# A change to a kernel

A Trainium2 kernel in Tile for eight cores. Each change is traced through the code before it is run; then its result is given, and at the end why.

## The inputs

From the reference program:

~~~python
D_MODEL = 1024
BATCH = 1
SEQ = 2048
DEPTH = 1
CHUNK = 64
D_MIX = D_MODEL
D_LRU = D_MIX // 2
D_ATTN = D_MIX - D_LRU
HEAD_DIM = 64
N_ATTN_HEADS = D_ATTN // HEAD_DIM
LRU_BLOCKS = 8
LRU_BLOCK_W = D_LRU // LRU_BLOCKS
CONV_W = 4
LRU_C = 8.0
Q_BLOCK = 128
N_IN = 2 * D_LRU + 4 * D_ATTN + N_ATTN_HEADS
DEEPNORM_ALPHA = (2.0 * DEPTH) ** 0.25
DEEPNORM_BETA = (8.0 * DEPTH) ** -0.25
LN_EPS = 1e-5
NEG_INF = -1e30
kernel_name = "hymba_rglru_fox_adaln_deepnorm"
_first_inputs = setup_float32
_narrow_inputs = setup_float32
~~~

The reference program's inputs, by name, type and shape, before any split over the cores:

~~~text
x: bfloat16 [1, 2048, 1024]
c: bfloat16 [1, 1024]
w_ada: bfloat16 [1, 1024, 3072]
b_ada: bfloat16 [1, 3072]
w_in: bfloat16 [1, 1024, 3080]
b_fgate: bfloat16 [1, 8]
conv_w: bfloat16 [1, 4, 512]
conv_b: bfloat16 [1, 512]
w_gate_a: bfloat16 [1, 8, 64, 64]
b_gate_a: bfloat16 [1, 512]
w_gate_x: bfloat16 [1, 8, 64, 64]
b_gate_x: bfloat16 [1, 512]
lru_lambda: bfloat16 [1, 512]
norm_lru: bfloat16 [1, 512]
norm_attn: bfloat16 [1, 512]
w_out: bfloat16 [1, 1024, 1024]
ln_gain: bfloat16 [1, 1024]
ln_bias: bfloat16 [1, 1024]
~~~

## The kernel

This version passes the check below.

~~~python
import contextlib
import math
from concourse import mybir, bass
from concourse.libnrt import PhysicalAddress, get_dma_mask_from_physical, logical_to_physical_core_id
AF = mybir.ActivationFunctionType
OP = mybir.AluOpType
AX = mybir.AxisListType
ET = mybir.EngineType
ALL = ("core_a", "core_b", "hbm")
NEG = -1e30
ALPHA = 2.0 ** 0.25
EPS = 1e-5
def input_shard_spec():
    return {
        "x": (None, ALL, None),
        "w_ada": (None, None, ALL),
        "b_ada": (None, ALL),
        "conv_w": (None, None, ALL),
        "conv_b": (None, ALL),
        "w_gate_a": (None, ALL, None, None),
        "b_gate_a": (None, ALL),
        "w_gate_x": (None, ALL, None, None),
        "b_gate_x": (None, ALL),
        "lru_lambda": (None, ALL),
        "norm_lru": (None, ALL),
        "norm_attn": (None, ALL),
    }
def kernel(tc, ins, outs):
    nc = tc.nc
    bf = mybir.dt.bfloat16
    f32 = mybir.dt.float32
    out = outs[0]
    G = [list(range(8))]
    V, S, P, T = nc.vector, nc.scalar, nc.gpsimd, nc.tensor
    with (
        tc.sbuf_pool(name="big", bufs=1) as big,
        tc.sbuf_pool(name="work", bufs=2) as work,
        tc.psum_pool(name="ps", bufs=2) as ps,
    ):
        every = [big.tile([128, 8, 8, 64], bf, name=f"every{j}") for j in range(4)]
        modall = big.tile([128, 8, 3], f32, name="modall")
        lfc = big.tile([128, 8, 2], f32, name="lfc")
        rml = big.tile([128, 8, 66], f32, name="rml")
        rma = [big.tile([64, 8, 128], bf, name=f"rma{t}") for t in range(2)]
        rsa = [big.tile([128, 8, 1], f32, name=f"rsa{t}") for t in range(2)]
        gath = [big.tile([128, 8, 1024], bf, name=f"gath{t}") for t in range(2)]
        def build(cc, order):
            s_ev, s_mod, s_lf, s_l, s_a, s_s, s_g = (
                cc.sems[0:4], cc.sems[4], cc.sems[5], cc.sems[6], cc.sems[7:9], cc.sems[9:11], cc.sems[11:16])
            def bcast(dst, src, sem, **kw):
                inc = cc.remote_dma_broadcast_einops(dst, src, remote_sem=sem, **kw)
                cc.wait_inc(sem, inc, acquire=[dst])
            S.preload_act_table_set("silu_and_others")
            cst = big.tile([8, 128], bf, name="cst")
            nc.sync.dma_start(out=cst[:], in_=ins["c"][0].rearrange("(k p) -> k p", k=8))
            xt = [big.tile([128, 1024], bf, name=f"xt{t}") for t in range(2)]
            nc.sync.dma_start(out=xt[0][:], in_=ins["x"][0, 0:128, :])
            wada = work.tile([128, 8, 384], bf, name="wada", tag="E", bufs=1)
            nc.sync.dma_start(out=wada[:], in_=ins["w_ada"][0].rearrange("(k p) n -> p k n", k=8))
            badas = big.tile([1, 384], bf, name="badas")
            nc.sync.dma_start(out=badas[:], in_=ins["b_ada"][:, :])
            nc.sync.dma_start(out=xt[1][:], in_=ins["x"][0, 128:256, :])
            pid = nc.sync.partition_id()
            wr = [big.tile([128, 8, 2, 64], bf, name=f"wr{m}") for m in range(3)]
            def load_w(m):
                for g in range(2):
                    src = ins["w_in"][0, :, bass.ds(pid * 64 + 512 * (2 * m + g), 64)]
                    nc.sync.dma_start(out=wr[m][:, :, g, :], in_=src.rearrange("(k p) f -> p k f", k=8))
            load_w(1)
            load_w(0)
            ident = big.tile([128, 128], bf, name="ident")
            P.memset(ident[:], 0.0)
            P.affine_select(out=ident[:], in_=ident[:], compare_op=OP.not_equal, fill=1.0, base=0,
                            pattern=[[-1, 128]], channel_multiplier=1)
            mhalf = big.tile([128, 8], f32, name="mhalf")
            P.memset(mhalf[:], -0.5)
            warm = big.tile([128, 512], bf, name="warm")
            V.memset(warm[:], 0.5)
            onesb = big.tile([128, 128], bf, name="onesb")
            V.memset(onesb[:], 1.0)
            onesf = big.tile([128, 128], f32, name="onesf")
            V.memset(onesf[:], 1.0)
            tiny = big.tile([128, 1], f32, name="tiny")
            V.memset(tiny[:], 1e-37)
            lnh = big.tile([128, 1], f32, name="lnh")
            V.memset(lnh[:], math.log(0.5))
            eps = big.tile([128, 1], f32, name="eps")
            V.memset(eps[:], EPS)
            zerob = big.tile([128, 128], bf, name="zerob")
            V.memset(zerob[:], 0.0)
            bones = big.tile([128, 2], bf, name="bones")
            V.memset(bones[:], 0.0)
            V.memset(bones[0:64, 0:1], 1.0)
            V.memset(bones[64:128, 1:2], 1.0)
            mones = big.tile([3, 128], bf, name="mones")
            V.memset(mones[:], -1.0)
            identf = big.tile([128, 128], f32, name="identf")
            P.tensor_copy(identf[:], ident[:])
            wf = big.tile([128, 8, 8], bf, name="wf")
            def keep_warm(n):
                pw = ps.tile([128, 2, 512], f32, name="pw", tag="w")
                for i in range(n):
                    T.matmul(pw[:, i % 2, :], onesb[:], warm[:], start=True, stop=True)
            cact = work.tile([8, 128], bf, name="cact")
            S.activation(cact[:], cst[:], AF.Silu)
            pc = ps.tile([128, 512], f32, name="pc", tag="pv")
            T.transpose(pc[:, 0:4].bitcast(bf), cact[:], ident[0:8, 0:8])
            cT = big.tile([128, 8], bf, name="cT")
            V.tensor_copy(cT[:], pc[:, 0:4].bitcast(bf))
            keep_warm(2)
            rs_, ag_ = [], []
            def ln_stats(t):
                st = work.tile([128, 2, 6], f32, name="st")
                for hh in range(2):
                    V.bn_stats(st[:, hh, :], xt[t][:, 512 * hh:512 * hh + 512])
                ag = work.tile([128, 2], f32, name="ag")
                V.bn_aggr(ag[:], st[:].rearrange("p a b -> p (a b)"))
                ve = work.tile([128, 1], f32, name="ve")
                V.tensor_scalar(ve[:], ag[:, 1:2], EPS, None, OP.add)
                rs = work.tile([128, 1], f32, name="rs")
                P.tensor_tensor(rs[:], ve[:], mhalf[:, 0:1], OP.pow)
                rs_.append(rs)
                ag_.append(ag)
            mine = [big.tile([128, 2, 8, 64], bf, name=f"mine{t}") for t in range(2)]
            def ln_apply(t):
                return ln_flip(ln_norm(t))
            def ln_norm(t):
                xh = work.tile([128, 1024], bf, name="xh", tag="xh", bufs=3)
                V.tensor_scalar(xh[:], xt[t][:], ag_[t][:, 0:1], rs_[t][:], OP.subtract, OP.mult)
                return xh
            def ln_flip(xh):
                pTs = []
                for kh in range(2):
                    pT = ps.tile([128, 2, 512], f32, name="pT", tag="w")[:, 0, :]
                    pTb = pT[:, 0:256].bitcast(bf).rearrange("p (k t) -> p k t", k=4)
                    for k in range(4):
                        kt = 4 * kh + k
                        T.transpose(pTb[:, k, :], xh[:, 128 * kt:128 * kt + 128], ident[:])
                    pTs.append(pTb.rearrange("p k (j t) -> p j k t", j=2))
                return pTs
            def ln_evac(t, pTs):
                V.tensor_copy(mine[t][:, :, 0:4, :], pTs[0])
                S.copy(mine[t][:, :, 4:8, :], pTs[1])
            def gather(t):
                for j in range(2):
                    bcast(every[2 * t + j][:], mine[t][:, j], s_ev[2 * t + j], repeat="R p k t -> S p R k t")
            ln_stats(0)
            pT0 = ln_apply(0)
            pm = ps.tile([128, 512], f32, name="pm", tag="pv")
            for i in range(3):
                for k in range(8):
                    T.matmul(pm[:, i:i + 1], wada[:, k, 128 * i:128 * i + 128], cT[:, k:k + 1],
                             start=(k == 0), stop=False)
                T.matmul(pm[:, i:i + 1], badas[:, 128 * i:128 * i + 128], onesb[0:1, 0:1],
                         start=False, stop=True)
            modc = big.tile([128, 3], f32, name="modc")
            V.tensor_copy(modc[:], pm[:, 0:3])
            keep_warm(8)
            bcast(modall[:], modc[:], s_mod, repeat="R p f -> S p R f")
            mod = modall[:].rearrange("p r i -> p (r i)")
            ln_evac(0, pT0)
            gather(0)
            P.memset(wf[:, 0, 0:1], 0.0)
            P.memset(wr[2][:, 0, 0, 0:1], 0.0)
            nc.sync.dma_start(out=wf[:], in_=ins["w_in"][0, :, 3072:3080].rearrange("(k p) f -> p k f", k=8))
            load_w(2)
            ln_stats(1)
            scl = big.tile([128, 8], f32, name="scl")
            V.tensor_scalar(scl[:], mod[:, 8:16], 1.0, None, OP.add)
            shb = big.tile([128, 8], bf, name="shb")
            V.tensor_copy(shb[:], mod[:, 0:8])
            wm = [big.tile([128, 8, 128], bf, name=f"wm{m}") for m in range(3)]
            bcol = big.tile([128, 3], f32, name="bcol")
            def modulate(m):
                for k in range(8):
                    V.tensor_scalar(wm[m][:, k, :], wr[m][:, k].rearrange("p g f -> p (g f)"), scl[:, k:k + 1], None,
                                    OP.mult)
            def wbias(m):
                pb = ps.tile([128, 512], f32, name="pb", tag="pv")
                for k in range(8):
                    T.matmul(pb[:, 0:1], wr[m][:, k].rearrange("p g f -> p (g f)"),
                             shb[:, k:k + 1], start=(k == 0), stop=(k == 7))
                V.tensor_copy(bcol[:, m:m + 1], pb[:, 0:1])
            qa = big.tile([128, 2048], bf, name="qa")
            ka = big.tile([128, 2048], bf, name="ka")
            xrB = big.tile([128, 1027], bf, name="xrB")
            sz = big.tile([128, 1024], bf, name="sz")
            vza = big.tile([128, 2048], bf, name="vza")
            def tok(ap, j):
                return ap.rearrange("p (r j t) -> p r j t", j=4, t=64)[:, :, j, :]
            def inproj_steps(j, m):
                pj = ps.tile([128, 512], f32, name="pj", **(dict(tag="s") if m < 2 else dict(tag="pv")))
                for k in range(8):
                    T.matmul(pj[:], wm[m][:, k, :], every[j][:, :, k, :], start=(k == 0), stop=(k == 7))
                    if k % 2 and k < 7:
                        yield
                pv3 = pj[:].rearrange("p (r t) -> p r t", r=8)
                if m == 0:
                    for h in range(2):
                        sl = slice(64 * h, 64 * h + 64)
                        V.tensor_scalar(tok(xrB[sl, 3:1027], j), pv3[0:64, 4 * h:4 * h + 4, :], bcol[0:64, 0:1], None,
                                        OP.add)
                    for h in range(2):
                        sl = slice(64 * h, 64 * h + 64)
                        S.activation(tok(sz[sl, :], j), pv3[64:128, 4 * h:4 * h + 4, :], AF.Silu,
                                     bias=bcol[64:128, 0:1])
                elif m == 1:
                    V.tensor_scalar(tok(qa[0:64, :], j), pv3[0:64], bcol[0:64, 1:2], 0.125, OP.add, OP.mult)
                    V.tensor_scalar(tok(ka[0:64, :], j), pv3[64:128], bcol[64:128, 1:2], None, OP.add)
                else:
                    S.activation(tok(vza[0:64, :], j), pv3[0:64], AF.Identity, bias=bcol[0:64, 2:3])
                    S.activation(tok(vza[64:128, :], j), pv3[64:128], AF.Silu, bias=bcol[64:128, 2:3])
            def inproj(j, m):
                for _ in inproj_steps(j, m):
                    pass
            modulate(1)
            wbias(1)
            xh1 = ln_norm(1)
            first = inproj_steps(0, 1)
            for _ in range(3):
                next(first)
            pT1 = ln_flip(xh1)
            ln_evac(1, pT1)
            next(first, None)
            gather(1)
            modulate(0)
            wbias(0)
            inproj(1, 1)
            triU = big.tile([128, 128], f32, name="triU")
            P.affine_select(out=triU[:], in_=onesf[:], compare_op=OP.is_ge, fill=0.0, base=0,
                            pattern=[[1, 128]], channel_multiplier=-1)
            maskqk = big.tile([128, 128], bf, name="maskqk")
            P.affine_select(out=maskqk[:], in_=zerob[:], compare_op=OP.is_ge, fill=NEG, base=0,
                            pattern=[[-1, 128]], channel_multiplier=1)
            maskkq = big.tile([128, 128], bf, name="maskkq")
            P.affine_select(out=maskkq[:], in_=zerob[:], compare_op=OP.is_ge, fill=NEG, base=0,
                            pattern=[[1, 128]], channel_multiplier=-1)
            wga = big.tile([128, 128], bf, name="wga")
            wgx = big.tile([128, 128], bf, name="wgx")
            P.memset(wga[:], 0.0)
            P.memset(wgx[:], 0.0)
            P.memset(qa[64:128, :], 0.0)
            P.memset(ka[64:128, :], 1.0)
            P.memset(xrB[0:64, 0:3], 0.0)
            bfg = big.tile([128, 8], bf, name="bfg")
            nc.sync.dma_start(out=bfg[:], in_=ins["b_fgate"][0].partition_broadcast(128))
            prow = big.tile([10, 2, 64], bf, name="prow")
            nc.sync.dma_start(out=prow[0:4, 0, :], in_=ins["conv_w"][0])
            for i, n in enumerate(["conv_b", "b_gate_a", "b_gate_x", "lru_lambda", "norm_lru", "norm_attn"]):
                nc.sync.dma_start(out=prow[4 + i:5 + i, 0, :], in_=ins[n][:, :])
            for h in range(2):
                sl = slice(64 * h, 64 * h + 64)
                nc.sync.dma_start(out=wga[sl, sl], in_=ins["w_gate_a"][0, 0])
                nc.sync.dma_start(out=wgx[sl, sl], in_=ins["w_gate_x"][0, 0])
            nc.sync.dma_start(out=qa[64:67, :], in_=mones[:].unsqueeze(1).to_broadcast([3, 16, 128]))
            P.tensor_copy(prow[:, 1, :], prow[:, 0, :])
            wfm = big.tile([128, 8, 8], bf, name="wfm")
            V.tensor_tensor(wfm[:], wf[:], scl[:].unsqueeze(2).to_broadcast([128, 8, 8]), OP.mult)
            inproj(0, 0)
            lfo = big.tile([128, 8, 2], f32, name="lfo")
            pf = ps.tile([128, 512], f32, name="pf", tag="pv")
            for k in range(8):
                T.matmul(pf[:, 16:24], shb[:, k:k + 1].to_broadcast([128, 128]), wf[:, k, :],
                         start=(k == 0), stop=(k == 7), skip_group_check=True)
            for t in range(2):
                for j in range(2):
                    for k in range(8):
                        T.matmul(pf[64 * j:64 * j + 64, 8 * t:8 * t + 8], mine[t][:, j, k, :], wfm[:, k, :],
                                 start=(k == 0), stop=(k == 7), skip_group_check=True)
            fz = work.tile([128, 2, 8], f32, name="fz")
            bff = work.tile([128, 8], f32, name="bff")
            V.tensor_tensor(bff[:], pf[:, 16:24], bfg[:], OP.add)
            V.tensor_tensor(fz[:], pf[:, 0:16].rearrange("p (t h) -> p t h", t=2),
                            bff[:].unsqueeze(1).to_broadcast([128, 2, 8]), OP.add)
            fab = work.tile([128, 2, 8], f32, name="fab")
            V.scalar_tensor_tensor(fab[:], fz[:], -1.0, fz[:], OP.mult, OP.max)
            S.preload_act_table_set("natural_log_exp_and_others")
            S.activation(fab[:], fab[:], AF.Exp, scale=-1.0)
            S.activation(fab[:], fab[:], AF.Ln, bias=1.0)
            V.scalar_tensor_tensor(lfo[:].rearrange("p h t -> p t h"), fz[:], 0.0, fab[:], OP.min, OP.subtract)
            bcast(lfc[:], lfo[:], s_lf, rearrange="R p S t -> S p R t")
            inproj(2, 1)
            pp = ps.tile([128, 512], f32, name="pp", tag="pv")
            T.transpose(pp[:, 0:5].bitcast(bf), prow[:].rearrange("r h c -> r (h c)"), ident[0:10, 0:10])
            pcol = big.tile([128, 10], f32, name="pcol")
            V.tensor_copy(pcol[:], pp[:, 0:5].bitcast(bf))
            cw, cb, lam = pcol[:, 0:4], pcol[:, 4:5], pcol[:, 7:8]
            sp = big.tile([128, 8], f32, name="sp")
            V.scalar_tensor_tensor(sp[:, 0:1], lam, -1.0, lam, OP.mult, OP.max)
            V.tensor_scalar(sp[:, 3:4], lam, -1.0, 0.0, OP.mult, OP.max)
            S.activation(sp[:, 1:2], sp[:, 0:1], AF.Exp, scale=-1.0)
            S.activation(sp[:, 2:3], sp[:, 1:2], AF.Ln, bias=1.0)
            S.preload_act_table_set("silu_and_others")
            inproj(1, 0)
            V.tensor_tensor(sp[:, 4:5], sp[:, 3:4], sp[:, 2:3], OP.add)
            sp4 = big.tile([128, 4], f32, name="sp4")
            V.tensor_scalar(sp4[:, 0:1], sp[:, 4:5], 4.0, None, OP.mult)
            V.tensor_scalar(sp4[:, 1:2], sp[:, 4:5], -4.0, None, OP.mult)
            V.tensor_scalar(sp4[:, 2:3], sp[:, 4:5], -8.0, None, OP.mult)
            hb = big.tile([128, 2], f32, name="hb")
            V.tensor_scalar(hb[:], pcol[:, 5:7], 0.5, None, OP.mult)
            dg = big.tile([128, 4, 128], bf, name="dg")
            for k in range(4):
                V.tensor_scalar(dg[:, k, :], ident[:], cw[:, k:k + 1], None, OP.mult)
            lf2 = lfc[:].rearrange("p r t -> p (r t)")
            cs = work.tile([128, 16], f32, name="cs")
            V.tensor_tensor_scan(cs[:], onesf[:, 0:16], lf2, 0.0, OP.mult, OP.add)
            cx = work.tile([128, 16], f32, name="cx")
            V.tensor_tensor(cx[:], cs[:], lf2, OP.subtract)
            inproj(3, 1)
            pd = ps.tile([128, 512], f32, name="pd", tag="pv")
            T.matmul(pd[:, 0:16], triU[:], lf2, start=True, stop=False)
            T.matmul(pd[:, 0:16], onesf[:], cx[:], start=False, stop=True)
            dd = work.tile([128, 16], f32, name="dd")
            V.tensor_copy(dd[:], pd[:, 0:16])
            d3 = work.tile([128, 3, 16], bf, name="d3")
            V.tensor_copy(d3[:, 0, :], dd[:])
            V.tensor_tensor(dd[:], dd[:], d3[:, 0, :], OP.subtract)
            V.tensor_copy(d3[:, 1, :], dd[:])
            V.tensor_tensor(dd[:], dd[:], d3[:, 1, :], OP.subtract)
            V.tensor_copy(d3[:, 2, :], dd[:])
            inproj(2, 0)
            modulate(2)
            wbias(2)
            pdt = ps.tile([128, 512], f32, name="pdt", tag="pv")
            pdb = pdt[0:48, 0:64].bitcast(bf)
            T.transpose(pdb, d3[:].rearrange("p s c -> p (s c)"), ident[:])
            drow = work.tile([48, 128], bf, name="drow")
            V.tensor_copy(drow[:], pdb)
            for s in range(3):
                nc.sync.dma_start(out=ka[64 + s:65 + s, :], in_=drow[16 * s:16 * s + 16, :])
                nc.sync.dma_start(out=qa[67 + s:68 + s, :], in_=drow[16 * s:16 * s + 16, :])
            inproj(3, 0)
            V.tensor_copy(xrB[64:128, 0:3], xrB[0:64, 1024:1027])
            va = big.tile([128, 16, 128], bf, name="va")
            P.memset(va[:, :, 0:64], 1.0)
            xa = [big.tile([128, 1024], f32, name=f"xa{t}") for t in range(2)]
            for t in range(2):
                P.tensor_scalar(xa[t][:], xt[t][:], ALPHA, None, OP.mult)
            wo = big.tile([128, 8, 1024], bf, name="wo")
            wov = ins["w_out"][0].rearrange("(k p) n -> p k n", k=8)
            nc.sync.dma_start(out=wo[:, 0:4], in_=wov[:, 0:4])
            nc.sync.dma_start(out=wo[:, 4:8], in_=wov[:, 4:8])
            gainb = big.tile([128, 1024], bf, name="gainb")
            biasb = big.tile([128, 1024], bf, name="biasb")
            nc.sync.dma_start(out=gainb[:], in_=ins["ln_gain"][0].partition_broadcast(128))
            nc.sync.dma_start(out=biasb[:], in_=ins["ln_bias"][0].partition_broadcast(128))
            pgt = ps.tile([128, 2, 512], f32, name="pgt", tag="w")
            for k in range(8):
                T.matmul(pgt[:, k // 4, 128 * (k % 4):128 * (k % 4) + 128],
                         mod[:, 16 + k:17 + k].to_broadcast([128, 128]), identf[:], start=True, stop=True)
            gateb = work.tile([128, 1024], bf, name="gateb", bufs=1)
            S.copy(gateb[:], pgt[:].rearrange("p a b -> p (a b)"))
            xc = big.tile([128, 1024], bf, name="xc")
            pcv = ps.tile([128, 2, 512], f32, name="pcv", tag="w")
            for n in range(2):
                for k in range(4):
                    T.matmul(pcv[:, n, :], dg[:, k, :], xrB[:, 512 * n + k:512 * n + k + 512],
                             start=(k == 0), stop=(k == 3))
            S.activation(xc[:], pcv[:].rearrange("p a b -> p (a b)"), AF.Identity, bias=cb)
            msl = big.tile([128, 8, 66], f32, name="msl")
            mslb = msl[:].bitcast(bf)
            msa = [big.tile([128, 8, 128], bf, name=f"msa{t}") for t in range(2)]
            qsa = [big.tile([128, 8, 1], f32, name=f"qsa{t}") for t in range(2)]
            ysq = work.tile([128, 2048], bf, name="ysq", tag="E", bufs=1)
            def sel(ap, t, g, lo):
                return ap.rearrange("p (s t i) -> p s t i", t=2, i=128)[:, 4 * g + lo:4 * g + 4, t, :]
            def rowmax(t, g):
                nm = work.tile([128, 4], bf, name="nm")
                for i in range(4):
                    qt = 8 * g + 2 * i + t
                    nk = 128 * (qt + 1)
                    nch = (nk + 511) // 512
                    nmt = work.tile([128, 4], f32, name="nmt")
                    for ch in range(nch):
                        w = min(512, nk - 512 * ch)
                        sp_ = ps.tile([128, 512], f32, name="s1", tag="s")
                        last = ch == nch - 1
                        T.matmul(sp_[:, 0:w], qa[:, 128 * qt:128 * qt + 128], ka[:, 512 * ch:512 * ch + w],
                                 start=True, stop=not last)
                        if last:
                            T.matmul(sp_[:, w - 128:w], ident[:], maskqk[:], start=False, stop=True)
                        V.tensor_reduce(nmt[:, ch:ch + 1], sp_[:, 0:w], axis=AX.X, op=OP.max, negate=True)
                        if last:
                            V.tensor_reduce(nm[:, i:i + 1], nmt[:, 0:nch], axis=AX.X, op=OP.min)
                        yield
                pmr = ps.tile([128, 512], f32, name="pmr", tag="s")
                for i in range(4):
                    T.matmul(pmr[96:97, 128 * i:128 * i + 128], nm[:, i:i + 1], ident[:], start=True, stop=True)
                S.copy(sel(qa[96:97, :], t, g, 0), pmr[96:97, :].rearrange("p (s i) -> p s i", s=4))
            def key_pairs(t, g):
                kmax = 8 * g + 6 + t
                kt = 0
                while kt <= kmax:
                    lo = max(0, (kt - t - 8 * g + 1) // 2)
                    pair = [kt]
                    if kt + 1 <= kmax and max(0, (kt + 2 - t - 8 * g) // 2) == lo:
                        pair.append(kt + 1)
                    yield t, g, pair, lo, kmax
                    kt += len(pair)
            def scores(t, g, pair, lo, kmax):
                n = 128 * (4 - lo)
                st2 = ps.tile([128, 2, 512], f32, name="st2", tag="w")
                for a, k in enumerate(pair):
                    diag = k >= 8 * g + t and (k - t) % 2 == 0
                    T.matmul(st2[:, a, 0:n], ka[:, 128 * k:128 * k + 128], sel(qa[:], t, g, lo),
                             start=True, stop=not diag)
                    if diag:
                        T.matmul(st2[:, a, 0:128], ident[:], maskkq[:], start=False, stop=True)
                pt = work.tile([128, 2, 512], bf, name="pt", bufs=4)
                S.activation(pt[:, 0:len(pair), 0:n], st2[:, 0:len(pair), 0:n], AF.Exp)
                return pt
            pvas = {}
            def values(t, g, pair, lo, kmax, pt):
                n = 128 * (4 - lo)
                if pair[0] == 0:
                    pvas[t, g] = ps.tile([128, 512], f32, name="pva", tag="pv")
                pva = pvas[t, g]
                for a, k in enumerate(pair):
                    T.matmul(pva[:, 512 - n:512], va[:, k, :], pt[:, a, 0:n], start=(k == 0), stop=(k == kmax),
                             skip_group_check=True)
                return pair[-1] == kmax
            def epilogue(t, g):
                pva = pvas[t, g]
                final = (t, g) == (1, 1)
                rc = work.tile([128, 512], f32, name="rc", bufs=1)
                S.activation(rc[64:128, :], pva[0:64, :], AF.Ln)
                S.activation(rc[64:128, :], rc[64:128, :], AF.Exp, scale=-1.0)
                ya = work.tile([128, 512], bf, name="ya")
                V.tensor_tensor(ya[64:128, :], pva[64:128, :], rc[64:128, :], OP.mult)
                yv = ya[64:128, :].rearrange("p (s i) -> p s i", s=4)
                if final:
                    S.activation(sel(ysq[64:128, :], t, g, 0), yv, AF.Square)
                else:
                    V.tensor_tensor(sel(ysq[64:128, :], t, g, 0), yv, yv, OP.mult)
                V.tensor_tensor(msa[t][64:128, 4 * g:4 * g + 4, :], yv, sel(vza[64:128, :], t, g, 0), OP.mult)
            def steps(f, n):
                for _ in range(n):
                    next(f, None)
            def rest(f):
                for _ in f:
                    pass
            def sumsq(dst, lo, ts):
                pss = ps.tile([128, 512], f32, name="pss", tag="s")
                for c, t in enumerate(ts):
                    for s in range(8):
                        T.matmul(pss[:, 8 * c + s:8 * c + s + 1],
                                 ysq[lo:lo + 64, 256 * s + 128 * t:256 * s + 128 * t + 128],
                                 onesb[lo:lo + 64, 0:1], start=True, stop=True)
                V.tensor_copy(dst, pss[:, 0:8 * len(ts)].rearrange("p (c s) -> p s c", s=8))
            def exchange_lru():
                sumsq(msl[:, :, 64:66], 0, (0, 1))
                bcast(rml[:], msl[:], s_l, rearrange="R p S f -> S p R f")
            def exchange(t):
                bcast(rma[t][:], msa[t][64:128], s_a[t], rearrange="R p S f -> S p R f")
                sumsq(qsa[t][:], 64, (t,))
                bcast(rsa[t][:], qsa[t][:], s_s[t], rearrange="R p S f -> S p R f")
            def gating():
                for k in range(8):
                    P.tensor_tensor(wo[:, k, :], wo[:, k, :], gateb[:], OP.mult)
                    yield
            def pairs(dst, src):
                sv = src.rearrange("p (a h) f -> p a h f", h=2)
                for h in range(2):
                    V.tensor_copy(dst[64 * h:64 * h + 64], sv[:, :, h, :])
            def early(t):
                yl = work.tile([128, 4, 128], bf, name="yl", bufs=1)
                pairs(yl, rml[64 * t:64 * t + 64].bitcast(bf)[:, :, 0:128])
                r1 = work.tile([128, 1], f32, name="r1")
                V.tensor_reduce(r1[:], rml[:, :, 64 + t:65 + t].rearrange("p r c -> p c r"), axis=AX.X, op=OP.add)
                S.activation(r1[:], r1[:], AF.Ln, scale=1.0 / 512, bias=eps[:])
                S.activation(r1[:], r1[:], AF.Exp, scale=-0.5)
                yield
                for n in range(2):
                    sl = slice(512 * n, 512 * n + 512)
                    pq = ps.tile([128, 512], f32, name="pq", tag="s")
                    for k in range(4):
                        T.matmul(pq[:], yl[:, k, :], wo[:, k, sl], start=(k == 0), stop=(k == 3))
                    V.scalar_tensor_tensor(xa[t][:, sl], pq[:], r1[:], xa[t][:, sl], OP.mult, OP.add)
                    yield
            def late(t, yo):
                yp = work.tile([128, 4, 128], bf, name="yp", bufs=1)
                pairs(yp, rma[t][:])
                ss = work.tile([128, 2], f32, name="ss")
                V.tensor_reduce(ss[:, 0:1], rsa[t][:].rearrange("p r c -> p c r"), axis=AX.X, op=OP.add)
                gg = work.tile([128, 2], f32, name="gg")
                S.activation(gg[:, 0:1], ss[:, 0:1], AF.Ln, scale=1.0 / 512, bias=eps[:])
                S.activation(gg[:, 0:1], gg[:, 0:1], AF.Exp, scale=0.5)
                V.tensor_scalar(ss[:, 1:2], ss[:, 0:1], EPS / 512, EPS * EPS, OP.mult, OP.add)
                po = [ps.tile([128, 512], f32, name=f"po{n}", tag="s") for n in range(2)]
                for n in range(2):
                    T.matmul(po[n][:], onesb[:], warm[:], start=True, stop=True)
                yield
                S.activation(po[0][:], xa[t][:, 0:512], AF.Identity, scale=gg[:, 0:1])
                V.tensor_scalar(po[1][:], xa[t][:, 512:1024], gg[:, 0:1], None, OP.mult)
                yield
                st = work.tile([128, 2, 6], f32, name="st3")
                for n in range(2):
                    sl = slice(512 * n, 512 * n + 512)
                    for k in range(4):
                        T.matmul(po[n][:], yp[:, k, :], wo[:, 4 + k, sl], start=False, stop=(k == 3),
                                 skip_group_check=True)
                    V.bn_stats(st[:, n, :], po[n][:])
                    yield
                ag = work.tile([128, 2], f32, name="ag3")
                V.bn_aggr(ag[:], st[:].rearrange("p a b -> p (a b)"))
                rs = work.tile([128, 1], f32, name="rs3")
                S.activation(rs[:], ag[:, 1:2], AF.Ln, bias=ss[:, 1:2])
                S.activation(rs[:], rs[:], AF.Exp, scale=-0.5)
                nmr = work.tile([128, 1], f32, name="nmr")
                V.scalar_tensor_tensor(nmr[:], ag[:, 0:1], -1.0, rs[:], OP.mult, OP.mult)
                xn = work.tile([128, 1024], bf, name="xn", tag="xh", bufs=3)
                S.activation(xn[:, 0:512], po[0][:], AF.Identity, scale=rs[:], bias=nmr[:])
                V.tensor_scalar(xn[:, 512:1024], po[1][:], ag[:, 0:1], rs[:], OP.subtract, OP.mult)
                for q in range(4):
                    sl = slice(256 * q, 256 * q + 256)
                    V.tensor_tensor(xn[:, sl], xn[:, sl], gainb[:, sl], OP.mult)
                    V.tensor_tensor(yo[:, sl], xn[:, sl], biasb[:, sl], OP.add)
            def collect(t, yo, cols, sems):
                for arm in tc.SwitchCoreId([ET.Pool, ET.SP], n=128):
                    lr = arm.logical % 8
                    base = arm.logical - lr
                    ph = [logical_to_physical_core_id(base + r, arm.node_id_4, trn_type="TRN2") for r in range(8)]
                    masks = [get_dma_mask_from_physical(p, ph[0]) for p in ph]
                    pa = PhysicalAddress.from_phys(ph[0])
                    ov = out[0].rearrange("(r t p) d -> t p r d", t=2, p=128)[t]
                    for c, sem in zip(cols, sems):
                        cc.remote_dma(gath[t][:, lr, c], yo[:, c], remote_sem=sem, pid=pa.pnc, routing_id=pa.rid,
                                      dma_engine_mask=masks[lr])
                        if lr == 0:
                            cc.wait_inc(sem, sum(bin(m).count("1") for m in masks), acquire=[gath[t][:, :, c]])
                            nc.sync.dma_start(out=ov[:, :, c], in_=gath[t][:, :, c])
            order.close()
            order.enter_context(tc.manual_schedule(engines={ET.PE, ET.Activation, ET.Pool, ET.SP}))
            rm00, rm01, rm10, rm11 = rowmax(0, 0), rowmax(0, 1), rowmax(1, 0), rowmax(1, 1)
            for _ in inproj_steps(0, 2):
                steps(rm00, 1)
            steps(rm00, 1)
            tg = []
            for gi, wg in enumerate((wga, wgx)):
                pg = ps.tile([128, 2, 512], f32, name="pg", tag="w")
                for n in range(2):
                    T.matmul(pg[:, n, :], wg[:], xc[:, 512 * n:512 * n + 512], start=True, stop=True)
                if gi == 0:
                    tt = work.tile([128, 1024], f32, name="tr", tag="L", bufs=3)
                else:
                    tt = work.tile([128, 1024], bf, name="ti", tag="xh", bufs=3)
                S.activation(tt[:], pg[:].rearrange("p a b -> p (a b)"), AF.Tanh, bias=hb[:, gi:gi + 1], scale=0.5)
                tg.append(tt)
                steps(rm00, 1)
            th = big.tile([128, 1024], bf, name="th")
            for _ in inproj_steps(1, 2):
                steps(rm01, 1)
            rest(rm00)
            S.activation(th[:], tg[0][:], AF.Tanh, scale=sp4[:, 0:1], bias=sp4[:, 0:1])
            for _ in inproj_steps(2, 2):
                steps(rm01, 1)
            steps(rm01, 2)
            for _ in inproj_steps(3, 2):
                steps(rm01, 1)
            steps(rm01, 1)
            S.preload_act_table_set("natural_log_exp_and_others")
            a2 = big.tile([128, 1024], bf, name="a2")
            la = work.tile([128, 1024], f32, name="la", tag="L", bufs=3)
            lm = work.tile([128, 1024], f32, name="lm", tag="L", bufs=3)
            hs = big.tile([128, 1024], bf, name="hs")
            hini = work.tile([128, 1], f32, name="hini")
            def vtrans():
                for hv in range(2):
                    pvt = ps.tile([128, 512], f32, name="pvt", tag="pv")
                    pvb = pvt[:].bitcast(bf)[:, 0:512].rearrange("p (c f) -> p c f", c=8)
                    for c in range(8):
                        T.transpose(pvb[:, c, :], vza[0:64, 1024 * hv + 128 * c:1024 * hv + 128 * c + 128],
                                    ident[0:64, 0:64])
                    V.tensor_copy(va[:, 8 * hv:8 * hv + 8, 64:128], pvb)
                V.tensor_scalar(vza[64:128, :], vza[64:128, :], pcol[64:128, 9:10], None, OP.mult)
            def lru():
                S.activation(a2[:], tg[0][:], AF.Exp, scale=sp4[:, 2:3], bias=sp4[:, 2:3])
                P.tensor_tensor(tg[1][:], tg[1][:], xc[:], OP.mult)
                P.tensor_tensor(tg[1][:], tg[1][:], xc[:], OP.add)
                V.tensor_scalar(a2[:], a2[:], 1.0, None, OP.add)
                V.tensor_tensor(a2[:], a2[:], th[:], OP.mult)
                yield
                S.activation(la[:], tg[0][:], AF.Exp, scale=sp4[:, 1:2], bias=sp4[:, 1:2])
                V.tensor_scalar(sz[:], sz[:], pcol[:, 8:9], None, OP.mult)
                yield
                S.activation(lm[:], a2[:], AF.Ln, bias=tiny[:])
                yield
                S.activation(a2[:], lm[:], AF.Exp, scale=0.5, bias=lnh[:])
                V.tensor_tensor(a2[:], a2[:], tg[1][:], OP.mult)
                yield
                V.tensor_tensor_scan(hs[0:64, :], la[0:64, :], a2[0:64, :], 0.0, OP.mult, OP.add)
                V.tensor_copy(hini[64:128, :], hs[0:64, 1023:1024])
                P.tensor_tensor(ysq[0:64, 0:1024], hs[0:64, :], hs[0:64, :], OP.mult)
                yield
                V.tensor_tensor_scan(hs[64:128, :], la[64:128, :], a2[64:128, :], hini[64:128, :], OP.mult, OP.add)
                P.tensor_tensor(ysq[0:64, 1024:2048], hs[64:128, :], hs[64:128, :], OP.mult)
                yield
                for h in range(2):
                    sl = slice(64 * h, 64 * h + 64)
                    for t in range(2):
                        hv = hs[sl, :].rearrange("p (s t i) -> p s t i", t=2, i=128)[:, :, t, :]
                        zv = sz[sl, :].rearrange("p (s t i) -> p s t i", t=2, i=128)[:, :, t, :]
                        V.tensor_tensor(mslb[64 * t:64 * t + 64, 4 * h:4 * h + 4, 0:128], hv, zv, OP.mult)
                    yield
            L = lru()
            yo = [work.tile([128, 1024], bf, name=f"yo{t}", bufs=1) for t in range(2)]
            C = gating()
            E0, E1, L0, L1 = early(0), early(1), late(0, yo[0]), late(1, yo[1])
            stream = [p for tg_ in ((0, 0), (0, 1), (1, 0), (1, 1)) for p in key_pairs(*tg_)]
            fill = {
                0: [(rm01, 2)], 1: [(L, 1), (rm01, 20), (rm10, 1)], 2: [(rm10, 2)], 3: [(L, 1), (rm10, 2)],
                4: [(rm10, 1), (C, 3)], 5: [(L, 1), (rm10, 20), (rm11, 1)], 6: [(L, 1), (rm11, 2)],
                7: [(rm11, 2), (C, 1)],
                8: [(rm11, 2), (C, 1)], 9: [(rm11, 2), (C, 1)], 10: [(rm11, 2), (C, 1)], 11: [(rm11, 2), (C, 1)],
                12: [(rm11, 20), (L, 1)], 13: [(L, 1)], 14: [(L, 1)], 15: [(L, 1)],
                18: [(E0, 2)], 19: [(E0, 2), (L0, 1)], 20: [(L0, 1)], 21: [(L0, 1)], 22: [(L0, 1)],
                23: [(L0, 2)],
            }
            queue = []
            def drain_one():
                p, pt = queue.pop(0)
                if values(*p, pt):
                    epilogue(p[0], p[1])
            for i, p in enumerate(stream):
                queue.append((p, scores(*p)))
                if i == 1:
                    vtrans()
                if len(queue) > 2:
                    drain_one()
                if i == 16:
                    exchange_lru()
                    exchange(0)
                for f, n in fill.get(i, []):
                    steps(f, n)
            drain_one()
            steps(E1, 2)
            drain_one()
            steps(E1, 2)
            collect(0, yo[0], [slice(0, 1024)], s_g[0:1])
            keep_warm(4)
            exchange(1)
            keep_warm(7)
            rest(L1)
            collect(1, yo[1], [slice(256 * c, 256 * c + 256) for c in range(4)], s_g[1:5])
        shared = [e[:] for e in every] + [modall[:], lfc[:]] + [rml[:]] + [r[:] for r in rma + rsa] + [g[:] for g in gath]
        with tc.collective(replica_groups=G, shared_outs=shared, sems=16) as cc:
            with contextlib.ExitStack() as order:
                order.enter_context(tc.manual_schedule(engines={ET.PE, ET.Activation, ET.DVE, ET.Pool, ET.SP}))
                build(cc, order)
~~~

## The check

Each version is built for the chip and then run in the instruction-level simulator with its race detector on. The run must end, and the outputs must be finite and agree with the reference within bounds. A version can fail by a data race, a semaphore race, a deadlock, NaN or inf, wrong values, a read of memory that it has not written, or a refusal by the build. The simulator fills memory that was never written with NaN and refuses most reads of bytes that still belong to an earlier tile. Tile gives a tile its slot at its first write; tiles of one tag take their slots in the order in which the code first writes them, while other ready work may be reordered; a deadlock over slots is found when the kernel is built.

## Change 1, to the kernel above

~~~diff
--- before.py
+++ after.py
@@ -46,7 +46,7 @@
         gath = [big.tile([128, 8, 1024], bf, name=f"gath{t}") for t in range(2)]
         def build(cc, order):
             s_ev, s_mod, s_lf, s_l, s_a, s_s, s_g = (
-                cc.sems[0:4], cc.sems[4], cc.sems[5], cc.sems[6], cc.sems[7:9], cc.sems[9:11], cc.sems[11:16])
+                cc.sems[0:4], cc.sems[4], cc.sems[5], cc.sems[6], cc.sems[7:9], cc.sems[9:11], cc.sems[11:19])
             def bcast(dst, src, sem, **kw):
                 inc = cc.remote_dma_broadcast_einops(dst, src, remote_sem=sem, **kw)
                 cc.wait_inc(sem, inc, acquire=[dst])
@@ -440,8 +440,8 @@
             def rest(f):
                 for _ in f:
                     pass
-            def sumsq(dst, lo, ts):
-                pss = ps.tile([128, 512], f32, name="pss", tag="s")
+            def sumsq(dst, lo, ts, tag="s"):
+                pss = ps.tile([128, 512], f32, name="pss", tag=tag)
                 for c, t in enumerate(ts):
                     for s in range(8):
                         T.matmul(pss[:, 8 * c + s:8 * c + s + 1],
@@ -453,7 +453,7 @@
                 bcast(rml[:], msl[:], s_l, rearrange="R p S f -> S p R f")
             def exchange(t):
                 bcast(rma[t][:], msa[t][64:128], s_a[t], rearrange="R p S f -> S p R f")
-                sumsq(qsa[t][:], 64, (t,))
+                sumsq(qsa[t][:], 64, (t,), "s" if t == 0 else "pv")
                 bcast(rsa[t][:], qsa[t][:], s_s[t], rearrange="R p S f -> S p R f")
             def gating():
                 for k in range(8):
@@ -614,8 +614,7 @@
                 7: [(rm11, 2), (C, 1)],
                 8: [(rm11, 2), (C, 1)], 9: [(rm11, 2), (C, 1)], 10: [(rm11, 2), (C, 1)], 11: [(rm11, 2), (C, 1)],
                 12: [(rm11, 20), (L, 1)], 13: [(L, 1)], 14: [(L, 1)], 15: [(L, 1)],
-                18: [(E0, 2)], 19: [(E0, 2), (L0, 1)], 20: [(L0, 1)], 21: [(L0, 1)], 22: [(L0, 1)],
-                23: [(L0, 2)],
+                17: [(E0, 1)], 19: [(E0, 1)], 20: [(E0, 1), (E1, 1)], 21: [(E1, 1), (L0, 1)], 22: [(E1, 1), (L0, 1)],
             }
             queue = []
             def drain_one():
@@ -633,18 +632,18 @@
                     exchange(0)
                 for f, n in fill.get(i, []):
                     steps(f, n)
+            quarters = [slice(256 * c, 256 * c + 256) for c in range(4)]
             drain_one()
-            steps(E1, 2)
             drain_one()
-            steps(E1, 2)
-            collect(0, yo[0], [slice(0, 1024)], s_g[0:1])
-            keep_warm(4)
+            steps(L0, 2)
             exchange(1)
-            keep_warm(7)
+            rest(L0)
+            collect(0, yo[0], quarters, s_g[0:4])
+            keep_warm(9)
             rest(L1)
-            collect(1, yo[1], [slice(256 * c, 256 * c + 256) for c in range(4)], s_g[1:5])
+            collect(1, yo[1], quarters, s_g[4:8])
         shared = [e[:] for e in every] + [modall[:], lfc[:]] + [rml[:]] + [r[:] for r in rma + rsa] + [g[:] for g in gath]
-        with tc.collective(replica_groups=G, shared_outs=shared, sems=16) as cc:
+        with tc.collective(replica_groups=G, shared_outs=shared, sems=19) as cc:
             with contextlib.ExitStack() as order:
                 order.enter_context(tc.manual_schedule(engines={ET.PE, ET.Activation, ET.DVE, ET.Pool, ET.SP}))
                 build(cc, order)
~~~

### Trace

1. Hunks in order.
 - `s_g` becomes `cc.sems[11:19]`, eight semaphores.
 - `sumsq` gains a `tag` argument, default `"s"`. `exchange(1)` passes `"pv"`, so its `pss` moves to the pv banks.
 - The `fill` table from i = 17 on changes: E0 at 17, 19, 20; E1 at 20, 21, 22; L0 at 21, 22.
 - The tail drops `steps(E1, 2)` twice, runs `steps(L0, 2)` and `rest(L0)` around `exchange(1)`, sends yo[0] in four quarters on `s_g[0:4]` and yo[1] on `s_g[4:8]`, and has a single `keep_warm(9)`.
 - `sems=19`.

2. Semaphores. The unpacking takes 0:4, 4, 5, 6, 7:9, 9:11 and 11:19, so the highest index is 18 and 19 semaphores suffice. `zip(cols, sems)` pairs four quarters with `s_g[0:4]` and four with `s_g[4:8]`. Does any sem serve two transfers? No: the two slices are disjoint, and each wait counts the engine bits of all eight masks for its own sem. This closes.

3. Quarters of collect(0). `gath[0][:, lr, c]` is [128, 256] and `yo[:, c]` is [128, 256]; `ov[:, :, c]` and `gath[t][:, :, c]` are both [128, 8, 256]. The four column ranges cover 0 to 1023 without overlap. This form is the one `collect(1, ...)` used before, now with t = 0; the shapes agree.

4. Length of `stream`, so that the fill indices can be placed.
 - (0,0): kmax = 6. kt = 0 has lo 0, and kt = 1 has lo 1, so the pairs are [0], [1,2], [3,4], [5,6]: 4 entries.
 - (0,1): kmax = 14. [0,1], [2,3], [4,5], [6,7], [8], [9,10], [11,12], [13,14]: 8 entries.
 - (1,0): kmax = 7, lo = kt//2: 4 entries.
 - (1,1): kmax = 15: 8 entries.
 The total is 24, i = 0 to 23. Entries 17 to 22 of `fill` are all reached.

5. Steps of the generators. `early` has segment 1 (yl, r1, no PSUM), segment 2 (n = 0, one `pq`), segment 3 (n = 1, one `pq`). `late` has segment 1 (yp, ss, gg, `po0`, `po1` with a warm matmul into each), segment 2 (the seeds), segment 3 (n = 0 matmuls and bn_stats), segment 4 (n = 1), segment 5 (xn and yo).
 New placement:
 - i = 17: E0 segment 1.
 - i = 19: E0 segment 2.
 - i = 20: E0 segment 3, then E1 segment 1.
 - i = 21: E1 segment 2, then L0 segment 1.
 - i = 22: E1 segment 3, then L0 segment 2.
 - After the drains: L0 segments 3 and 4, then `exchange(1)`, then L0 segment 5.

6. Does E1 overwrite `yl` while E0 needs it? `yl` has `bufs=1`. E0's last read is in segment 3 at i = 20, before E1 segment 1 in the same fill list. The slot's release depends on those reads, which come earlier on PE. It closes. `rml`, read by E0 at i = 17, is acquired in `exchange_lru()` at i = 16.

7. Tag "s" slots. `tc.psum_pool(name="ps", bufs=2)` gives "s" two slots, one bank each; "w" takes two slots of two banks and "pv" two of one, which makes 4 + 2 + 2 = 8 banks, all that the Trainium skill's PSUM page gives per partition. Who holds "s" from i = 20?
 - i = 20: E0's `pq` for n = 1; released after its `scalar_tensor_tensor`.
 - i = 21: E1's `pq` for n = 0; released after its `scalar_tensor_tensor`. Then `T.matmul(po[n][:], onesb[:], warm[:], ...)` for n = 0 and 1: `po0` takes the slot freed by E0's `pq`, `po1` the one freed by E1's first `pq`. Both slots are now held.
 - i = 22: `(E1, 1)` runs segment 3, which executes `pq = ps.tile(..., tag="s")` and `T.matmul(pq[:], yl[:, k, :], wo[:, k, sl], ...)`. This is a third tile, and it needs `po0` or `po1` released.

8. When is `po0` released? Its last accessors are the n = 0 matmuls with `start=False`, `V.bn_stats(st[:, 0, :], po[0][:])` and `S.activation(xn[:, 0:512], po[0][:], ...)`. The matmuls are in L0 segment 3, run by `steps(L0, 2)` after the stream loop. The activation is in segment 5, run by `rest(L0)`. `po1` likewise waits for its n = 1 matmuls and the `V.tensor_scalar` of segment 5. Neither is finished before i = 22.

9. Could the scheduler move E1's `pq` ahead of `po`, or the L0 matmuls ahead of `pq`? The order block closed before the stream is replaced by `tc.manual_schedule(engines={ET.PE, ET.Activation, ET.Pool, ET.SP})`, so PE keeps code order. On PE: the warm matmuls of `po0` and `po1`, then E1's `pq` for n = 1, and later L0's n = 0 matmuls. Tiles of one tag are also first written in code order. DVE is free to reorder, but the missing accessors of `po` include PE matmuls behind the blocked one. So `pq` waits for the slot of `po0` or `po1`, both of them wait for L0's matmuls, and those stand behind `pq` on PE. The cycle is closed whatever the timing.

10. Does the old order avoid this? Its L0 began at i = 19, after E0 had finished, and ran its five segments by i = 23; both E1 `pq` tiles came after that. No "s" tile was requested between `po` and its last read. The new table removes that property.

11. Remaining places, briefly. `sumsq` under "pv" for `exchange(1)`: `pva` of (1,0) is finished by its epilogue, and that of (1,1) by the last `drain_one()`, so a slot comes free. That retag keeps `pss` off "s" while `po` lives, but it does nothing for E1's second `pq`. `late(1)` begins only after `rest(L0)`, so `yp` and `po` would have been free by then. `xn` uses tag "xh" with three slots, and its earlier holders are finished.

12. Weighing. The semaphores, the quarters, `yl` and the "pv" retag close. The third "s" tile at i = 22 does not: two `po` tiles hold both slots, and their release lies behind the waiting matmul on the same in-order engine. The cycle is certain on every schedule and concerns slots, so the build should be the one to report it, before any value or race could matter. The forecast is a deadlock.

Verdict before the run: it deadlocks (chance of passing: 3 in 100).

### Result

The version deadlocked.

~~~text
concourse.bass_interp.DeadlockException: Deadlock detected!
Tile pq_1206 (needed by I-1207, InstMatmult from kernel.py::478) is waiting for a slot of tag 's' of pool 'ps' (bufs=2); all of that tag's slots are held by po0_1194, po1_1195.
If the tiles on a line above must be live at the same time, raise bufs= for their tag or give some of them another tag.
Core 0, ins I-1208, InstMatmult from kernel.py::478 deadlocked waiting for instruction I-1207, InstMatmult from kernel.py::478 to start in instruction I-1208
Core 0, ins I-1209, InstMatmult from kernel.py::478 deadlocked waiting for instruction I-1208, InstMatmult from kernel.py::478 to start in instruction I-1209
Core 0, ins I-1211, InstTensorScalarPtr from kernel.py::479 deadlocked waiting for instruction I-1210, InstMatmult from kernel.py::478 to complete in instruction I-1211
Core 0, ins I-1215, InstMatmult from kernel.py::406 deadlocked waiting for instruction I-1210, InstMatmult from kernel.py::478 to start in instruction I-1215
Core 0, ins I-1216, InstMatmult from kernel.py::406 deadlocked waiting for instruction I-1215, InstMatmult from kernel.py::406 to start in instruction I-1216
Core 0, ins I-1217, InstMatmult from kernel.py::409 deadlocked waiting for instruction I-1216, InstMatmult from kernel.py::406 to start in instruction I-1217
Core 0, ins I-1217, InstMatmult from kernel.py::409 deadlocked waiting for instruction I-1215, InstMatmult from kernel.py::406 to start in instruction I-1217
Core 0, ins I-1219, InstActivation from kernel.py::411 deadlocked waiting for instruction I-1215, InstMatmult from kernel.py::406 to complete in instruction I-1219
Core 0, ins I-1219, InstActivation from kernel.py::411 deadlocked waiting for instruction I-1217, InstMatmult f
~~~

## Trying a fix

Steps 7 to 9 found this fault: `pq_1206`, needed by I-1207 (line 478), is E1's second `pq`, and `po0_1194` and `po1_1195` are L0's pair. The repair must place E1's last segment before L0's first. Reordering does so within the two "s" slots; PSUM has no spare bank.

~~~diff
--- before.py
+++ after.py
@@ -615,5 +615,5 @@
                 8: [(rm11, 2), (C, 1)], 9: [(rm11, 2), (C, 1)], 10: [(rm11, 2), (C, 1)], 11: [(rm11, 2), (C, 1)],
                 12: [(rm11, 20), (L, 1)], 13: [(L, 1)], 14: [(L, 1)], 15: [(L, 1)],
-                17: [(E0, 1)], 19: [(E0, 1)], 20: [(E0, 1), (E1, 1)], 21: [(E1, 1), (L0, 1)], 22: [(E1, 1), (L0, 1)],
+                17: [(E0, 1)], 19: [(E0, 1)], 20: [(E0, 1), (E1, 1)], 21: [(E1, 1)], 22: [(E1, 1), (L0, 2)],
             }
             queue = []
~~~

Both E1 `pq` tiles are requested before `po0` and `po1`, and their readers depend on nothing of L0. No later "s" tile comes before `rest(L0)`, since the `pss` of `exchange(1)` uses "pv". L0 still enters the tail with two segments done. The space total is unchanged. The remaining risk is a fault that the deadlock hid, in the 19 semaphores or the reordered exchange and quarter sends; their recount closes, so passing is likely. Chance of passing: 88 in 100.

The patched version passed the check.

The run confirms that the reordered table ends the slot wait; it was not run on a chip. The patch cures the fault: E1 writes its last `pq` before the `po` pair exists. It gives up L0's first segment at i = 21, while L0's second stays at 22. Finishing E1 at 21 with `21: [(E1, 2), (L0, 1)]` is another place to mend. That the repair "must" put E1's last segment before L0's first was too strict: by the code, that segment could also run after `rest(L0)` and before `rest(L1)`, when the `po` pair of L0 has had its last reads. Neither alternative was run. The quarters and the "pv" retag passed only together, so neither is proven alone.

## Why change 1 failed

The rule comes from the code (`bufs=2`, PE kept in order by `manual_schedule`) and from the check's statement that tiles of one tag are first written in code order: a slot's release must not stand behind the write that waits for the slot. Before the change, L0 ran whole between the last step of E0 and the first `pq` of E1, so its pair met no other "s" tile.

On a chip. The build stops while the instructions are being ordered, so no program exists and nothing reaches a chip.

The trace in hindsight. The forecast was right, by the real cause, and steps 7 to 9 decided it.

Recounted: 24 stream entries (4 + 8 + 4 + 8), three segments of `early`, five of `late`, eight PSUM banks, 19 semaphores. In the old table L0 takes four steps at 19 to 22 and its last at 23, as step 10 says.

The patched version shows that the quarters, `s_g[0:4]`, `s_g[4:8]` and the "pv" retag pass the check together. No step rested on left-out lines.

To carry over. When a change interleaves generators that share a PSUM tag, list the tag's live tiles at each step in code order. A tile held across yields must not fill the last slot while another generator still has a tile of that tag to write ahead, on an ordered engine, of work that the release needs.
